# A change to a kernel

A Trainium2 kernel in raw Bass. Each change is traced through the code before it is run; then its result is given, and at the end why.

## The inputs

From the reference program:

~~~python
D_MODEL = 1024
BATCH = 1
SEQ = 1024
DEPTH = 1
DEC_BATCH = 1
DEC_SEQ = 32
PAST_LEN = 1024
CHUNK = 64
D_MIX = D_MODEL
RET_HEADS = 4
RET_DK = 128
RET_DV = 128
HG_HEADS = 4
HG_DK = 128
HG_DV = 128
RET_QK = RET_HEADS * RET_DK
RET_W = RET_HEADS * RET_DV
HG_QK = HG_HEADS * HG_DK
HG_W = HG_HEADS * HG_DV
IN_SIZES = (RET_QK, RET_QK, RET_W, RET_W, HG_QK, HG_QK, HG_W, HG_W)
D_IN = RET_QK * 2 + RET_W * 2 + HG_QK * 2 + HG_W * 2
N_GROUPS = 4
EXP_PER_GROUP = 4
N_EXPERTS = N_GROUPS * EXP_PER_GROUP
TOP_K = 2
D_EXPERT = 512
ROPE_BASE = 10000.0
EPS = 1e-6
kernel_name = "hymba_retention_hgrn2_hmoe_stream_step"
_drawn_inputs = setup_inputs
def setup_inputs(seed: int = 0) -> dict:
    key = jax.random.key(seed)
    ks = jax.random.split(key, 24)
    f32 = jnp.float32
    D = D_MODEL
    n = lambda k, shape, s: jax.random.normal(k, shape, f32) * s
    return {
        'x_prompt': n(ks[0], (BATCH, SEQ, D), 1.0),
        'x_sample': n(ks[1], (DEC_BATCH, DEC_SEQ, D), 1.0),
        'c_prompt': n(ks[2], (BATCH, D), 1.0),
        'c_sample': n(ks[3], (DEC_BATCH, D), 1.0),
        'state_ret': n(ks[4], (DEPTH, DEC_BATCH, RET_HEADS, RET_DK, RET_DV), 1.0),
        'state_hgrn': n(ks[5], (DEPTH, DEC_BATCH, HG_HEADS, HG_DK, HG_DV), 1.0),
        'W_ada': n(ks[6], (DEPTH, D, 6 * D), 0.5 * D ** -0.5),
        'b_ada': n(ks[7], (DEPTH, 6 * D), 0.02),
        'norm1_g': 1.0 + n(ks[8], (DEPTH, D), 0.02),
        'norm2_g': 1.0 + n(ks[9], (DEPTH, D), 0.02),
        'W_in': n(ks[10], (DEPTH, D, D_IN), D ** -0.5),
        'ret_norm_g': 1.0 + n(ks[11], (DEPTH, RET_W), 0.02),
        'hgrn_norm_g': 1.0 + n(ks[12], (DEPTH, HG_W), 0.02),
        'hgrn_lb_logits': n(ks[13], (DEPTH + 1, HG_QK), 0.5),
        'W_out': n(ks[14], (DEPTH, D_MIX, D), D_MIX ** -0.5),
        'W_router_group': n(ks[15], (DEPTH, D, N_GROUPS), D ** -0.5),
        'b_router_group': n(ks[16], (DEPTH, N_GROUPS), 0.01),
        'W_router_expert': n(ks[17], (DEPTH, D, N_EXPERTS), D ** -0.5),
        'b_router_expert': n(ks[18], (DEPTH, N_EXPERTS), 0.01),
        'W_gate_e': n(ks[19], (DEPTH, N_EXPERTS, D, D_EXPERT), D ** -0.5),
        'W_up_e': n(ks[20], (DEPTH, N_EXPERTS, D, D_EXPERT), D ** -0.5),
        'W_down_e': n(ks[21], (DEPTH, N_EXPERTS, D_EXPERT, D), D_EXPERT ** -0.5),
        'final_norm_g': 1.0 + n(ks[22], (D,), 0.02),
    }
def setup_inputs(seed=0):
    import zlib
    import numpy as np
    out = dict(_drawn_inputs(seed))
    spreads = {}
    factors = {'norm1_g': 2.866,
     'norm2_g': 5.837,
     'ret_norm_g': 8.0,
     'hgrn_norm_g': 8.0,
     'b_router_group': 8.0,
     'b_router_expert': 27.949,
     'final_norm_g': 7.836}
    for name, (base, spread) in spreads.items():
        noise = np.random.default_rng([zlib.crc32(name.encode()), seed]).standard_normal(out[name].shape)
        drawn = base * np.exp(spread * noise) if base else spread * noise
        out[name] = __import__('jax').numpy.asarray(drawn.astype(out[name].dtype))
    for name, factor in factors.items():
        out[name] = (out[name] * factor).astype(out[name].dtype)
    return out
~~~

## The kernel

This version passes the check below. Parts that the changes do not touch are left out, as marked.

~~~python
from contextlib import ExitStack
import numpy as np
import concourse.bass as bass
from concourse import mybir
F32 = mybir.dt.float32
F32R = mybir.dt.float32r
I32 = mybir.dt.int32
ALU = mybir.AluOpType
ACT = mybir.ActivationFunctionType
AX = mybir.AxisListType.X
P = 128
D = 1024
KD = D // P
SEQ = 1024
DEC = 32
PAST = 1024
NTOK = SEQ + DEC
NP_T = SEQ // P
NT = NP_T + 1
HEADS = 4
D_IN = 4096
# ... lines 22 to 24 left out
NE = N_GROUPS * PER_GROUP
F = 512
# ... lines 27 to 39 stand in the diff
AT = dict(zip(CONSTS, np.cumsum([0, *CONSTS.values()])[:-1].tolist()))
N_CONST = sum(CONSTS.values())
def width(i):
    return P if i < NP_T else DEC
# ... lines 44 to 74 left out
def allocate(nc, ctx, phase):
    def sb(name, shape, dt=F32):
        return ctx.enter_context(nc.sbuf_tensor(f"{phase}_{name}", shape, dt))
    def ps(name, shape):
        return ctx.enter_context(nc.psum_tensor(f"{phase}_{name}", shape, F32))
    def sem(name):
        return ctx.enter_context(nc.semaphore(f"{phase}_{name}"))
    return sb, ps, sem
def carry(e, idle):
    e.sem_inc(idle, 1)
def f32(ap):
    return ap.bitcast(F32)
def phase_condition(nc, s):
    with ExitStack() as ctx:
        sb, ps, sem = allocate(nc, ctx, "condition")
        rows = sb("rows", [56, P])
        w_ada = sb("w_ada_in", [P, 2, KD, 512])
        xt = sb("xt", [P, 3, D])
        h32 = sb("h32", [P, KD, NTOK])
        mod_row = sb("mod_row", [2, 4, 512])
        mod_col = sb("mod_col", [P, 16, 2])
        gain = sb("gain", [P, KD, 2])
# ... lines 97 to 106 left out
        w_in = [sem(f"w_in{n}") for n in range(2)]
        c_silu, cols_t, cols_done, ct_done = sem("c_silu"), sem("cols_t"), sem("cols_done"), sem("ct_done")
        ms_done, rstd_done, xn_done, xt_done = sem("ms_done"), sem("rstd_done"), sem("xn_done"), sem("xt_done")
        xlow, xhigh = sem("xlow_copied"), sem("xhigh_copied")
# ... lines 111 to 117 stand in the diff
        @block.sync
        def _(sp):
            sp.dma_start(s.consts[:, :], a["consts"]).then_inc(const_in, 16)
            split = [(0, 8, a["c_prompt"][0]), (8, 16, a["c_sample"][0]), (16, 32, a["b_ada"][0, 0:2 * D]),
                     (32, 40, a["norm1_g"][0]), (40, 44, a["hgrn_lb_logits"][0]),
                     (44, 48, a["hgrn_lb_logits"][1]), (48, 52, a["ret_norm_g"][0]),
                     (52, 56, a["hgrn_norm_g"][0])]
            for lo, hi, src in split:
                sp.dma_start(rows[lo:hi, :], src.rearrange("(k p) -> k p", p=P)).then_inc(rows_in, 16)
            w_view = a["W_ada"][0].rearrange("(k p) n -> p k n", p=P)
            for i in range(NT):
                if i >= 3:
                    sp.wait_ge(xt_done, i - 2)
                src = a["x_prompt"][0, i * P:(i + 1) * P, :] if i < NP_T else a["x_sample"][0]
                sp.dma_start(xt[0:width(i), i % 3, :], src).then_inc(x_in[i % 3], 16)
                if i % 2 == 0 and i < 8:
                    b = i // 2
# ... lines 135 to 140 stand in the diff
            act.activation(h32[:, 0:4, i * P:i * P + w], ps_x[2 * (i % 2)][:, :, 0:w], ACT.Copy).then_inc(xlow, 1)
        @block.scalar
        def _(act):
            act.wait_ge(eps_set, 1)
# ... lines 145 to 195 left out
        def _(dve):
# ... lines 197 to 235 left out
            dve.tensor_tensor(mod_col[:, :, :], ps_mod[:, 0:32].rearrange("p (j s) -> p j s", s=2),
                              s.cols[:, 0:16].unsqueeze(2).broadcast_to([P, 16, 2]), ALU.add).then_inc(mod_added, 1)
            dve.wait_ge(mod_added, 1)
            dve.scalar_tensor_tensor(out=gain[:, :, :], in0=mod_col[:, 8:16, :], scalar=1.0,
                                     in1=s.cols[:, 16:24].unsqueeze(2).broadcast_to([P, KD, 2]),
                                     op0=ALU.add, op1=ALU.mult).then_inc(gain_done, 1)
# ... lines 242 to 262 stand in the diff
        hk = sb("hk", [P, NTOK])
# ... lines 264 to 277 left out
        turned = sb("turned", [P, 3, P])
# ... lines 279 to 289 left out
        s_sa = sb("s_sample", [P, 2, P])
        ada_bias = sb("ada_bias", [2, D])
        ada_row = sb("ada_row", [2, D])
        ps_p = [ps(f"ps_proj{n}", [P, 512]) for n in range(2)]
        ps_tr = ps("ps_tr", [P, 4, P])
# ... lines 295 to 298 left out
        ps_ot = ps("ps_ot", [P, 4, P])
        wide = ps_lv[:, 256:384]
        lv = ps_lv[:, 0:(SMALL + 1) * 32].rearrange("p (s l) -> p s l", l=32)
        raw_in = [sem(f"raw_in{n}") for n in range(4)]
        hi_done, lo_done, t_done, t_read = sem("hi_done"), sem("lo_done"), sem("t_done"), sem("t_read")
        proj_done, ada_done, ada_read = sem("proj_done"), sem("ada_done"), sem("ada_read")
        bias_in, ada_out = sem("bias_in"), sem("ada_out")
        f_done, logf_done, hk_done = sem("f_done"), sem("logf_done"), sem("hk_done")
        roped, rot_done, v_done, kdec_done = sem("roped"), sem("rot_done"), sem("v_done"), sem("kdec_done")
        tr_done, qkt_done, qd_done = sem("tr_done"), sem("qkt_done"), sem("qd_done")
# ... lines 309 to 314 left out
            sem("normed_done"))
# ... lines 316 to 322 stand in the diff
                  ah_done, ahc_done, ar_done, o_done, s_done, ms_done, seed_log, seed_done, norm_step,
                  normed_done, kd_copied, ot_done, out_done, *o_stored, sp_stored, ss_stored, ss_in]
# ... lines 325 to 331 stand in the diff
            n["round"] = e.snap(g * 1)
            return n
        @block.sync
# ... lines 335 to 369 stand in the diff
                pool.sem_inc(semaphore, PRIMED)
            pool.memset(a_hg[:, :, :], 0.0).then_inc(cleared, 1)
            with pool.Fori(0, R) as g:
# ... lines 373 to 399 left out
                for i in range(NT + 2):
                    if i >= 2:
                        refine(i - 2)
                    if i < NT:
# ... lines 404 to 418 stand in the diff
                        act.wait_ge(t_done, n[12] + (3 * j + c + 1))
                        if j == 0:
                            if c == 0:
                                act.wait_ge(out_done, n[9])
                            act.activation(log_f[:, at], src, ACT.Sigmoid)
                            last = act.activation(hk[:, at], src, ACT.Sigmoid, scale=-1.0)
                        elif j == 1:
                            last = act.activation(hq[:, at], src, ACT.Copy, scale=SCALE)
# ... lines 427 to 446 stand in the diff
                    act.wait_ge(o_done, n[9] + (i + 1))
# ... lines 448 to 466 left out
                def decays(i):
# ... lines 468 to 474 left out
                    for lo, hi in parts:
# ... lines 476 to 493 stand in the diff
                    if i >= 2:
                        act.wait_ge(roped, n[9] + (i - 1))
                    act.activation(qkv[0:w, b, :], ps_p[b][0:w, :], ACT.Copy).then_inc(v_done, 1)
# ... lines 497 to 506 left out
                for i in range(NT + 2):
                    if i >= 2:
# ... lines 509 to 520 stand in the diff
                        act.wait_ge(out_done, n[9] + (t + 1))
                        dst = s.o_scr.rearrange("(c g p) t -> g p c t", c=2, g=HEADS)
                        act.dma_start(dst[bass.ds(n["round"], 1), :, :, t * P:t * P + w].rearrange("g p c t -> (g p) c t"),
                                      o_out[:, t % 2, :, 0:w]).then_inc(o_stored[t % 2], 16)
                    if i == NT:
# ... lines 526 to 533 stand in the diff
            act.wait_ge(ss_stored, 32 * R + PRIMED)
            act.wait_ge(ada_out, 16 * R + PRIMED)
        @block.tensor
        def _(pe):
            pe.wait_ge(cleared, 1)
            with pe.Fori(0, R) as g:
                n = counts(pe, g)
                def turned_block(j):
                    pe.wait_ge(lo_done, n[8] + (j + 1))
# ... lines 543 to 549 stand in the diff
                        at = pieces[c]
# ... lines 551 to 558 left out
                def project(i, half):
                    w = width(i)
                    out = ps_p[i % 2][0:w, :]
                    if half == 0:
                        if i == 0:
                            pe.wait_ge(lo_done, n[8] + 8)
                            pe.wait_ge(t_read, n[12] + 12)
                        elif i >= 2:
                            pe.wait_ge(v_done, n[9] + (i - 1))
                    for k in range(4 * half, 4 * half + 4):
                        xhi, xlo = s.h_hi[:, k, i * P:i * P + w], s.h_lo[:, k, i * P:i * P + w]
                        whi = w_hi[:, k].rearrange("p u n -> p (u n)")
                        wlo = w_lo[:, k].rearrange("p u n -> p (u n)")
                        pe.matmul(out, xhi, whi, start=(k == 0), stop=False)
                        pe.matmul(out, xhi, wlo, start=False, stop=False)
                        last = pe.matmul(out, xlo, whi, start=False, stop=(k == KD - 1))
                    if half:
                        last.then_inc(proj_done, 1)
                def scores(i):
# ... lines 578 to 596 left out
                    for j in range(w // 32):
                        at = slice(32 * j, 32 * j + 32)
                        for c in range(SMALL):
                            pe.matmul(lv[at, c, :], k_lv[:, 3 + c, at], q_lv[:, 2 + c, at], start=True, stop=True)
# ... lines 601 to 606 stand in the diff
                        carry(pe, idle)
                    pe.matmul(ps_a[0:w, 0:w], k_t[:, 0:w], q_t[:, 0:w], start=True, stop=True).then_inc(ra_done, 1)
                def mix(i):
# ... lines 610 to 632 left out
# ... lines 633 to 695 stand in the diff
# ... lines 696 to 726 left out
                def gated(i):
                    w, b = width(i), i % 2
# ... lines 729 to 734 stand in the diff
                            out=o_out[:, b, c, 0:w], in0=ps_ot[:, c, 0:w], scalar=s.cols[:, bass.ds(col, 1)],
                            in1=gate[:, c, i * P:i * P + w], op0=ALU.mult, op1=ALU.mult)
                    last.then_inc(out_done, 1)
                def scored(i):
                    w, b = width(i), i % 2
                    dve.wait_ge(qkt_done, n[9] + (i + 1))
                    qd = dve.snap(g * P + AT["q_decay"])
                    dve.tensor_tensor(qd_t[:, 0:w], q_t[:, 0:w], s.consts[:, bass.ds(qd, w)], ALU.mult)\
                       .then_inc(qd_done, 1)
                    dve.wait_ge(lv_done, n[9] + (i + 1))
                    dve.wait_ge(ah_done, n[9] + i)
                    mask = s.const("level_mask")[0:w].rearrange("p (s l) -> p s l", l=32)
                    dve.tensor_tensor(masked[0:w], lv[0:w], mask, ALU.mult).then_inc(masked_done, 1)
                    dve.wait_ge(masked_done, n[9] + (i + 1))
                    for j in range(w // 32):
                        at = slice(32 * j, 32 * j + 32)
                        last = dve.tensor_reduce(a_hg[at, b, at], masked[at].rearrange("p s l -> p l s"), AX, ALU.add)
                    last.then_inc(ah_done, 1)
                    dve.wait_ge(ra_done, n[9] + (i + 1))
                    rd = dve.snap(g * P + AT["ret_decay"])
                    dve.tensor_tensor(a_ret[0:w, 0:w], ps_a[0:w, 0:w], s.consts[0:w, bass.ds(rd, w)], ALU.mult)\
                       .then_inc(ar_done, 1)
# ... lines 757 to 766 left out
                def rotary(i):
# ... lines 768 to 778 left out
                    pair = lambda t, half: t[0:w].rearrange("p (c a) d -> p c a d", a=2)[:, :, half, :]
# ... lines 780 to 809 stand in the diff
            src = s.args[name][0, bass.ds(x, 1), rows, half * 256:(half + 1) * 256]
            e.dma_start(dst.rearrange("p (k m n) -> p k m n", k=2, m=2)[:, :, m, :],
                        src.rearrange("e (k p) n -> p (e k) n", p=P)).then_inc(arrived, 16)
    else:
        rows = slice((c - 8) * P, (c - 7) * P)
        for m in range(2):
            at = slice(512 * m, 512 * m + 512)
            src = s.args["W_down_e"][0, bass.ds(x, 1), rows, at]
            e.dma_start(dst[:, at], src.rearrange("e p n -> p (e n)")).then_inc(arrived, 16)
def phase_output(nc, s):
    with ExitStack() as ctx:
        sb, ps, sem = allocate(nc, ctx, "output")
        raw = s.raw
        w_hi = sb("w_hi", [P, KD, D], F32R)
        w_lo = sb("w_lo", [P, KD, D], F32R)
        mod = [sb("mod", [P, 3, D]), raw[:, 3:6]]
        gain = sb("gain", [P, D])
# ... lines 827 to 839 left out
# ... lines 840 to 846 stand in the diff
# ... lines 847 to 849 left out
        ms_done, root_done, rstd_step, scaled, h2_done = (sem("ms_done"), sem("root_done"), sem("rstd_step"),
                                                          sem("scaled"), sem("h2_done"))
        t_done, t_read, l_done, l_read = sem("t_done"), sem("t_read"), sem("l_done"), sem("l_read")
        cleared, list_clear, token_done = sem("cleared"), sem("list_clear"), sem("token_done")
        route, exp_done, both_done, counted = sem("route"), sem("exp_done"), sem("both_done"), sem("counted")
        less_max, slots_done, scattered, prefetched = (sem("less_max"), sem("slots_done"), sem("scattered"),
                                                       sem("prefetched"))
# ... lines 857 to 869 left out
        before = sb("before", [P, NT + 1, NE])
# ... lines 871 to 884 left out
        block = ctx.enter_context(nc.Block())
        a = s.args
# ... lines 887 to 896 stand in the diff
# ... lines 897 to 899 left out
                if i >= 2:
# ... lines 901 to 913 stand in the diff
# ... lines 914 to 917 left out
            sp.dma_start(b_route[:, 0:4], a["b_router_group"].broadcast_to([P, 4])).then_inc(route_in, 16)
# ... lines 919 to 921 left out
            for i in range(NT):
# ... lines 923 to 927 left out
# ... lines 928 to 937 stand in the diff
# ... lines 938 to 957 left out
        def _(act):
# ... lines 959 to 971 left out
            def exponentials(i):
                w = width(i)
                for n in range(2):
# ... lines 975 to 983 stand in the diff
# ... lines 984 to 1057 left out
        def _(dve):
# ... lines 1059 to 1121 left out
                then(dve.memset(t[:, :, :], 0.0))
# ... lines 1123 to 1129 stand in the diff
                                                in1=gain[0:rows, :], op0=ALU.add, op1=ALU.mult)
# ... lines 1131 to 1187 left out
def phase_experts(nc, s):
# ... lines 1189 to 1195 stand in the diff
        x_hi = sb("x_hi", [P, KD, P], F32R)
# ... lines 1197 to 1199 left out
        h_hi = sb("h_hi", [P, KF, P], F32R)
        h_lo = sb("h_lo", [P, KF, P], F32R)
# ... lines 1202 to 1209 left out
        hi_done, lo_done, used = sem("hi_done"), sem("lo_done"), sem("used")
# ... lines 1211 to 1213 left out
        y0_done, y1_done, y_stored, idle = sem("y0_done"), sem("y1_done"), sem("y_stored"), sem("idle")
        block = ctx.enter_context(nc.Block())
# ... lines 1216 to 1229 left out
        def _(sp):
            def load(x, c, wait):
# ... lines 1232 to 1240 stand in the diff
                for c in range(CH):
                    load(x, c, sp.snap(x * CH + (c + 1 - RAW)))
        @block.gpsimd
        def _(pool):
# ... lines 1245 to 1277 left out
        def _(act):
            def split(x, c, t):
                act.wait_ge(raw_in[c % RAW], act.snap(x * 64 + 32 * (c // RAW + 1)) if t is not None
                            else 32 * (c // RAW + 1))
                if t is not None:
                    act.wait_ge(used, act.snap(t * CH + (c + 1)))
                act.activation(w_hi[:, c], raw[:, c % RAW], ACT.Copy).then_inc(hi_done, 1)
# ... lines 1285 to 1288 left out
            def tile(x, t, j, last, last_expert):
# ... lines 1290 to 1310 left out
                act.wait_ge(used, act.snap(t * CH + CH))
# ... lines 1312 to 1317 stand in the diff
            x_high(-1)
# ... lines 1319 to 1322 left out
        def _(dve):
            def split(x, c, first):
                dve.wait_ge(hi_done, c + 1 if first else dve.snap(x * CH + (c + 1)))
                dve.tensor_tensor(w_lo[:, c], raw[:, c % RAW], f32(w_hi[:, c]), ALU.subtract).then_inc(lo_done, 1)
# ... lines 1327 to 1420 left out
        sb, ps, sem = allocate(nc, ctx, "combine")
# ... lines 1422 to 1426 left out
        gain = sb("gain", [P, D])
# ... lines 1428 to 1431 left out
        first_done, summed, gated, added, ms_done, root_done, rstd_done, out_done = (
            sem(n) for n in ("first_done", "summed", "gated", "added", "ms_done", "root_done", "rstd_done",
                             "out_done"))
        stored = sem("stored")
        block = ctx.enter_context(nc.Block())
        @block.sync
        def _(sp):
            for q, rows in ((0, P), (1, DEC)):
                sp.dma_start(gate[0:rows, q], s.mod_scr[q:q + 1, 3 * D:4 * D].broadcast_to([rows, D]))\
                  .then_inc(rows_in, 16)
            sp.dma_start(gain[:, :], s.args["final_norm_g"].unsqueeze(0).broadcast_to([P, D])).then_inc(rows_in, 16)
        @block.gpsimd
        def _(pool):
            for i in range(NT):
                w = width(i)
                if i >= B:
                    pool.wait_ge(summed, i - B + 1)
                for c in range(2):
                    pool.indirect_dma_start(out=y[0:w, i % B, c, :], out_offset=None, in_=s.y_scr[0:SLOTS, :],
                                            in_offset=bass.IndirectOffsetOnAxis(ap=s.slot[0:w, c, i:i + 1], axis=0))\
                        .then_inc(y_in[i % B], 16)
# ... lines 1453 to 1500 left out
def build(nc, args, outs):
    s = Shared()
    s.args, s.outs = args, outs
    with ExitStack() as ctx:
        sb, ps, sem = allocate(nc, ctx, "all")
        s.consts = sb("consts_sb", [P, N_CONST])
        s.eps = sb("eps", [P, 1])
        s.o_scr = nc.dram_tensor("o_scratch", [D, NTOK], F32).ap()
# ... lines 1509 to 1511 left out
        s.y_scr = nc.dram_tensor("y_scratch", [ROWS, D], F32).ap()
# ... lines 1513 to 1518 stand in the diff
            s.cols = sb2("cols", [P, 40])
            s.bound = sb2("bound", [P, 2, HEADS])
            s.h_hi = sb2("h_hi", [P, KD, NTOK], F32R)
            s.h_lo = sb2("h_lo", [P, KD, NTOK], F32R)
# ... lines 1523 to 1534 stand in the diff
        "b_router_group", "W_router_expert", "b_router_expert", "W_gate_e", "W_up_e", "W_down_e", "final_norm_g"]
# ... lines 1536 to 1538 left out
def kernel(**inputs):
# ... lines 1540 to 1543 left out
    for name in [*_INS, "consts"]:
        a = np.ascontiguousarray(constants() if name == "consts" else inputs[name])
        arrays[f"in_{name}_dram"] = a
        args[name] = nc.dram_tensor(f"in_{name}_dram", a.shape, mybir.dt.from_np(a.dtype), kind="ExternalInput").ap()
    for name, shape in _OUTS.items():
        outs[name] = nc.dram_tensor(f"out_{name}_dram", shape, F32, kind="ExternalOutput").ap()
# ... lines 1550 to 1552 left out
~~~

## The check

Each version is built for the chip and then run in the instruction-level simulator with its race detector on. The run must end, and the outputs must be finite and agree with the reference within bounds. A version can fail by a data race, a semaphore race, a deadlock, NaN or inf, wrong values, a read of memory that it has not written, or a refusal by the build. The simulator fills memory that was never written with NaN and refuses most reads of bytes that still belong to an earlier tile.

## Change 1, to the kernel above

~~~diff
--- before.py
+++ after.py
@@ -27,13 +27,15 @@
 KF = F // P
 CHUNKS = 12
 RAW = 6
+W_OUT_AT = (4, 5, 0, 1, 2, 3, 4, 5)
+UNIT_AT = (2560, 2048, 1536, 3584, 0, 512, 1024, 3072)
 SLOTS = 2 * NTOK
 ROWS = SLOTS + NT * P
 PIECE = NTOK // 3
 SCALE = float(np.float32(128.0) ** np.float32(-0.5))
 LEVELS = (64, 32, 16, 8, 4, 2, 1)
 SMALL = 5
-PRIMED = 1
+PRIMED = 4
 CONSTS = dict(ident=P, ones=P, tri=P, cos=NT * 64, sin=NT * 64, ret_decay=HEADS * P, q_decay=HEADS * P,
               level_mask=(SMALL + 1) * 32, k_decay=2 * HEADS, s_decay=2 * HEADS, iota=NE, limits=8,
               place=NE, token=NT)
@@ -111,7 +113,7 @@
         ada_done, ada_copied, mod_t, mod_added, gain_done = (sem("ada_done"), sem("ada_copied"), sem("mod_t"),
                                                              sem("mod_added"), sem("gain_done"))
         h_done, hi_done, lb_exp, lb_step = sem("h_done"), sem("hi_done"), sem("lb_exp"), sem("lb_step")
-        lo_done, root_done, eps_set = sem("lo_done"), sem("root_done"), sem("eps_set")
+        root_done, eps_set, fetched = sem("root_done"), sem("eps_set"), sem("fetched")
         block = ctx.enter_context(nc.Block())
         ident = s.const("ident")
         a = s.args
@@ -135,6 +137,10 @@
                     if b >= 2:
                         sp.wait_ge(ada_done, b - 1)
                     sp.dma_start(w_ada[:, b % 2], w_view[:, :, b * 512:(b + 1) * 512]).then_inc(w_in[b % 2], 16)
+            for u in range(4):
+                sp.dma_start(s.raw[:, u].rearrange("p (k n) -> p k n", k=KD), a["W_in"][0]
+                             .rearrange("(k p) n -> p k n", p=P)[:, :, UNIT_AT[u]:UNIT_AT[u] + P]).then_inc(fetched, 16)
+            sp.wait_ge(fetched, 64)
         def copy_low(act, i):
             w = width(i)
             act.wait_ge(xt_done, i + 1)
@@ -242,21 +248,24 @@
             dve.wait_ge(gain_done, 1)
             dve.wait_ge(xlow, NT)
             dve.wait_ge(xhigh, NT)
-            for k in range(KD + 1):
-                if k < KD:
-                    dve.tensor_scalar(h32[:, k, 0:SEQ], h32[:, k, 0:SEQ], gain[:, k, 0:1], mod_col[:, k, 0:1],
-                                      ALU.mult, ALU.add)
-                    dve.tensor_scalar(h32[:, k, SEQ:NTOK], h32[:, k, SEQ:NTOK], gain[:, k, 1:2],
-                                      mod_col[:, k, 1:2], ALU.mult, ALU.add).then_inc(h_done, 1)
-                if k:
+            for k in range(KD):
+                dve.tensor_scalar(h32[:, k, 0:SEQ], h32[:, k, 0:SEQ], gain[:, k, 0:1], mod_col[:, k, 0:1],
+                                  ALU.mult, ALU.add)
+                dve.tensor_scalar(h32[:, k, SEQ:NTOK], h32[:, k, SEQ:NTOK], gain[:, k, 1:2],
+                                  mod_col[:, k, 1:2], ALU.mult, ALU.add).then_inc(h_done, 1)
+                if k % 2:
                     dve.wait_ge(hi_done, k)
-                    dve.tensor_tensor(s.h_lo[:, k - 1, :], h32[:, k - 1, :], f32(s.h_hi[:, k - 1, :]),
-                                      ALU.subtract).then_inc(lo_done, 1)
+                    dve.tensor_tensor(s.h_lo[:, k - 1, :], h32[:, k - 1, :], f32(s.h_hi[:, k - 1, :]), ALU.subtract)
+        @block.gpsimd
+        def _(pool):
+            for k in range(1, KD, 2):
+                pool.wait_ge(hi_done, k + 1)
+                pool.tensor_tensor(s.h_lo[:, k, :], h32[:, k, :], f32(s.h_hi[:, k, :]), ALU.subtract)
 def phase_mixers(nc, s):
     R = HEADS
     with ExitStack() as ctx:
         sb, ps, sem = allocate(nc, ctx, "mixers")
-        raw = sb("raw", [P, 4, KD, P])
+        raw = s.raw.rearrange("p u (k n) -> p u k n", k=KD)
         w_hi = sb("w_hi", [P, KD, 4, P], F32R)
         w_lo = sb("w_lo", [P, KD, 4, P], F32R)
         log_f = sb("log_f", [P, NTOK])
@@ -316,7 +325,7 @@
         kd_copied, ot_done, out_done = sem("kd_copied"), sem("ot_done"), sem("out_done")
         o_stored = [sem(f"o_stored{n}") for n in range(2)]
         sp_stored, ss_stored, ss_in = sem("sp_stored"), sem("ss_stored"), sem("ss_in")
-        cleared, idle = sem("cleared"), sem("idle")
+        cleared, idle, fetched = sem("cleared"), sem("idle"), sem("fetched")
         primed = [*raw_in, hi_done, lo_done, t_done, t_read, proj_done, ada_done, ada_read, bias_in, ada_out,
                   f_done, logf_done, hk_done, roped, rot_done, v_done, kdec_done, tr_done, qkt_done, qd_done,
                   cum_done, diff_done, abs_done, exp_done, ql_done, kl_done, lv_done, ra_done, masked_done,
@@ -325,7 +334,6 @@
         block = ctx.enter_context(nc.Block())
         a = s.args
         ident = s.const("ident")
-        unit_at = [2560, 2048, 1536, 3584, 0, 512, 1024, 3072]
         pieces = [slice(n * PIECE, (n + 1) * PIECE) for n in range(3)]
         def counts(e, g):
             n = {m: e.snap(g * m + PRIMED) for m in (1, 2, 8, 9, 12, 16, 32, 36, 64, 80)}
@@ -335,35 +343,48 @@
         def _(sp):
             w_in = a["W_in"][0].rearrange("(k p) n -> p k n", p=P)
             w_ada = a["W_ada"][0].rearrange("(k p) n -> p k n", p=P)
+            def load(g, u):
+                if u < 8:
+                    at = nc.s_assert_within(sp.snap(g * P + UNIT_AT[u]), 0, D_IN - P,
+                                            skip_runtime_bounds_check_because="a round is at most the last")
+                    src = w_in[:, :, bass.ds(at, P)]
+                else:
+                    at = sp.snap(g * D + (2 * D + (u - 8) * P))
+                    src = w_ada[:, :, bass.ds(at, P)]
+                if u < 4:
+                    sp.wait_ge(ada_done, sp.snap(g * 8 + (u - 3 + PRIMED)))
+                elif u < 12:
+                    sp.wait_ge(lo_done, sp.snap(g * 8 + (u - 3 + PRIMED)))
+                else:
+                    sp.wait_ge(ada_done, sp.snap(g * 8 + (u - 11 + PRIMED)))
+                carry(sp, idle)
+                sp.dma_start(raw[:, u % 4], src).then_inc(raw_in[u % 4], 16)
+                if u == 8:
+                    head = sp.snap(g * 1)
+                    sp.wait_ge(ss_stored, sp.snap(g * 32 + PRIMED))
+                    carry(sp, idle)
+                    for n, name in enumerate(("state_ret", "state_hgrn")):
+                        sp.dma_start(s_sa[:, n:n + 1, :],
+                                     a[name][0, 0, bass.ds(head, 1)].rearrange("h k v -> k h v"))\
+                          .then_inc(ss_in, 16)
+                    at = sp.snap(g * D + 2 * D)
+                    sp.wait_ge(ada_read, sp.snap(g * 1 + PRIMED))
+                    carry(sp, idle)
+                    sp.dma_start(ada_bias[:, :], a["b_ada"][0:1, bass.ds(at, D)].broadcast_to([2, D]))\
+                      .then_inc(bias_in, 16)
+            for u in range(4):
+                sp.sem_inc(raw_in[u], 16)
             with sp.Fori(0, R) as g:
-                for u in range(16):
-                    if u < 8:
-                        at = sp.snap(g * P + unit_at[u])
-                        src = w_in[:, :, bass.ds(at, P)]
-                    else:
-                        at = sp.snap(g * D + (2 * D + (u - 8) * P))
-                        src = w_ada[:, :, bass.ds(at, P)]
-                    if u < 4:
-                        sp.wait_ge(ada_done, sp.snap(g * 8 + PRIMED))
-                    elif u < 12:
-                        sp.wait_ge(lo_done, sp.snap(g * 8 + (u - 3 + PRIMED)))
-                    else:
-                        sp.wait_ge(ada_done, sp.snap(g * 8 + (u - 11 + PRIMED)))
-                    carry(sp, idle)
-                    sp.dma_start(raw[:, u % 4], src).then_inc(raw_in[u % 4], 16)
-                    if u == 8:
-                        head = sp.snap(g * 1)
-                        sp.wait_ge(ss_stored, sp.snap(g * 32 + PRIMED))
-                        carry(sp, idle)
-                        for n, name in enumerate(("state_ret", "state_hgrn")):
-                            sp.dma_start(s_sa[:, n:n + 1, :],
-                                         a[name][0, 0, bass.ds(head, 1)].rearrange("h k v -> k h v"))\
-                              .then_inc(ss_in, 16)
-                        at = sp.snap(g * D + 2 * D)
-                        sp.wait_ge(ada_read, sp.snap(g * 2 + PRIMED))
-                        carry(sp, idle)
-                        sp.dma_start(ada_bias[:, :], a["b_ada"][0:1, bass.ds(at, D)].broadcast_to([2, D]))\
-                          .then_inc(bias_in, 16)
+                for u in range(4, 16):
+                    load(g, u)
+                with sp.If(g < R - 1):
+                    for u in range(4):
+                        load(g + 1, u)
+            for k in range(6):
+                if k == 2:
+                    sp.wait_ge(ada_done, 8 * R + PRIMED)
+                sp.dma_start(s.raw[:, W_OUT_AT[k]], a["W_out"][0, k * P:(k + 1) * P, :]).then_inc(fetched, 16)
+            sp.wait_ge(fetched, 16 * 6)
         @block.gpsimd
         def _(pool):
             for semaphore in primed:
@@ -404,15 +425,21 @@
                         keys(i)
         @block.scalar
         def _(act):
+            def split(u, raws, before):
+                act.wait_ge(raw_in[u % 4], raws + 16 * (u // 4 + 1))
+                if before is not None:
+                    act.wait_ge(*before)
+                act.activation(w_hi[:, :, u % 4, :], raw[:, u % 4], ACT.Copy).then_inc(hi_done, 1)
+            for u in range(4):
+                split(u, PRIMED, None)
             with act.Fori(0, R) as g:
                 n = counts(act, g)
-                def split(u):
-                    act.wait_ge(raw_in[u % 4], n[64] + 16 * (u // 4 + 1))
-                    if u < 4:
-                        act.wait_ge(proj_done, n[9])
-                    else:
-                        act.wait_ge(t_done, n[12] + 3 * (u - 3))
-                    act.activation(w_hi[:, :, u % 4, :], raw[:, u % 4], ACT.Copy).then_inc(hi_done, 1)
+                def split_here(u):
+                    split(u, n[64], (t_done, n[12] + 3 * (u - 3)))
+                def split_next(units):
+                    with act.If(g < R - 1):
+                        for u in units:
+                            split(u, n[64] + 64, (proj_done, n[9] + 9))
                 def read_block(j):
                     for c in range(3):
                         at, src = pieces[c], ps_p[(3 * j + c) % 2][:, 0:PIECE]
@@ -427,20 +454,16 @@
                         else:
                             last = act.activation(gate[:, j - 2, at], src, ACT.Silu)
                         last.then_inc(t_read, 1)
-                split(0)
-                split(1)
                 read_block(0)
-                split(2)
+                split_here(4)
                 read_block(1)
                 act.wait_ge(f_done, n[1] + 1)
                 act.activation(log_f[:, :], log_f[:, :], ACT.Ln).then_inc(logf_done, 1)
-                split(3)
-                split(4)
+                split_here(5)
                 read_block(2)
-                split(5)
+                split_here(6)
                 read_block(3)
-                split(6)
-                split(7)
+                split_here(7)
                 act.preload_act_table_set("natural_log_exp_and_others")
                 def squares_of(i):
                     w, b = width(i), i % 2
@@ -476,18 +499,21 @@
                         last = act.activation(decay[:, lo:hi, 0:w], decay[:, lo:hi, 0:w], ACT.Exp, scale=-1.0)
                     last.then_inc(exp_done, 1)
                 def copies(i):
-                    w, b = width(i), i % 2
+                    w = width(i)
                     act.wait_ge(tr_done, n[9] + (i + 1))
                     if w == P:
                         act.activation(turned[:, :, :], ps_tr[:, 0:3, :], ACT.Copy).then_inc(qkt_done, 1)
+                    else:
+                        act.activation(turned[:, 0:2, 0:w], ps_tr[:, 0:2, 0:w], ACT.Copy)
+                        act.activation(turned[0:w, 2, :], ps_tr[0:w, 2, :], ACT.Copy).then_inc(qkt_done, 1)
+                def wide_levels(i):
+                    w, b = width(i), i % 2
+                    if w == P:
                         act.wait_ge(masked_done, n[9] + (i + 1))
                         act.activation(a_hg[0:64, b, 64:128], wide[0:64, 64:128], ACT.Copy)
                         act.activation(a_hg[0:32, b, 32:64], wide[0:32, 32:64], ACT.Copy)
                         act.activation(a_hg[64:96, b, 96:128], wide[64:96, 96:128], ACT.Copy)\
                            .then_inc(ahc_done, 1)
-                    else:
-                        act.activation(turned[:, 0:2, 0:w], ps_tr[:, 0:2, 0:w], ACT.Copy)
-                        act.activation(turned[0:w, 2, :], ps_tr[0:w, 2, :], ACT.Copy).then_inc(qkt_done, 1)
                 def values(i):
                     w, b = width(i), i % 2
                     act.wait_ge(proj_done, n[9] + (i + 1))
@@ -509,12 +535,18 @@
                         squares_of(i - 2)
                     if i < NT:
                         decays(i)
+                    if 1 <= i <= NT:
+                        copies(i - 1)
                     if i >= 2:
                         normalise(i - 2)
                     if 1 <= i <= NT:
-                        copies(i - 1)
+                        wide_levels(i - 1)
                     if i < NT:
                         values(i)
+                    if i == NT:
+                        split_next((0,))
+                    if i == NT + 1:
+                        split_next((1,))
                     if i >= 2:
                         t = i - 2
                         w = width(t)
@@ -526,8 +558,9 @@
                         store_states("prompt", NP_T - 1, sp_stored)
                     if i == NT + 1:
                         store_states("sample", NT - 1, ss_stored)
-                        act.wait_ge(ada_read, n[2] + 2)
+                        act.wait_ge(ada_read, n[1] + 1)
                         act.dma_start(s.mod_scr[:, bass.ds(act.snap(g * D), D)], ada_row[:, :]).then_inc(ada_out, 16)
+                        split_next((2, 3))
             act.wait_ge(o_stored[0], 16 * 5 * R + PRIMED)
             act.wait_ge(o_stored[1], 16 * 4 * R + PRIMED)
             act.wait_ge(sp_stored, 32 * R + PRIMED)
@@ -543,7 +576,6 @@
                     for c in range(3):
                         p = 3 * j + c
                         if p == 0:
-                            pe.wait_ge(ada_read, n[2])
                             pe.wait_ge(v_done, n[9])
                         elif p >= 2:
                             pe.wait_ge(t_read, n[12] + (p - 1))
@@ -601,6 +633,8 @@
                         tok = slice(i * P + 32 * j, i * P + 32 * j + 32)
                         last = pe.matmul(lv[at, SMALL, :], hk[:, tok], hq[:, tok], start=True, stop=True)
                     last.then_inc(lv_done, 1)
+                def retention_scores(i):
+                    w = width(i)
                     pe.wait_ge(qkt_done, n[9] + (i + 1))
                     pe.wait_ge(ar_done, n[9] + i)
                     if w < P:
@@ -633,63 +667,63 @@
                     if i:
                         last = pe.matmul(ps_o[0:w, 1, :], q_in[:, b, 0:w], st[:, 1, :], start=False, stop=True)
                     last.then_inc(o_done, 1)
+                def condition(u):
+                    pe.wait_ge(raw_in[u % 4], n[64] + 16 * (u // 4 + 1))
+                    for k in range(KD):
+                        last = pe.matmul(ps_ot[0:2, 2, :], s.cT[:, k, :], raw[:, u % 4, k, :],
+                                         start=(k == 0), stop=(k == KD - 1))
+                    last.then_inc(ada_done, 1)
                 def turn_out(i):
                     w = width(i)
+                    pe.wait_ge(out_done, n[9] + i)
+                    if i < 8:
+                        condition(8 + i)
                     pe.wait_ge(normed_done, n[9] + (i + 1))
-                    pe.wait_ge(out_done, n[9] + i)
                     if w < P:
                         carry(pe, idle)
                     for c in range(2):
                         last = pe.transpose(ps_ot[:, c, 0:w], normed[0:w, c, :], ident[0:w, 0:w])
                     last.then_inc(ot_done, 1)
-                def condition(units):
-                    for u in units:
-                        pe.wait_ge(raw_in[u % 4], n[64] + 16 * (u // 4 + 3))
-                        if u % 4 == 0:
-                            pe.wait_ge(v_done, n[9] + (8 + u // 4))
-                        for k in range(KD):
-                            last = pe.matmul(ps_p[1 - u // 4][0:2, (u % 4) * P:(u % 4 + 1) * P], s.cT[:, k, :],
-                                             raw[:, u % 4, k, :], start=(k == 0), stop=(k == KD - 1))
-                        last.then_inc(ada_done, 1)
                 for j in range(4):
                     turned_block(j)
-                for i in range(NT):
-                    project(i, 0)
+                for i in range(NT + 2):
+                    if i < NT:
+                        project(i, 0)
+                    if 1 <= i <= NT:
+                        scores(i - 1)
                     if i >= 2:
                         turn_out(i - 2)
-                    if i >= 1:
-                        scores(i - 1)
-                    project(i, 1)
-                    if i >= 1:
+                    if 1 <= i <= NT:
+                        retention_scores(i - 1)
+                    if i < NT:
+                        project(i, 1)
+                    if 1 <= i <= NT:
                         mix(i - 1)
-                condition(range(0, 3))
-                turn_out(NT - 2)
-                scores(NT - 1)
-                condition(range(3, 6))
-                mix(NT - 1)
-                condition(range(6, 8))
-                turn_out(NT - 1)
         @block.vector
         def _(dve):
+            def split(u, units):
+                dve.wait_ge(hi_done, units + (u + 1))
+                dve.tensor_tensor(w_lo[:, :, u % 4, :], raw[:, u % 4], f32(w_hi[:, :, u % 4, :]),
+                                  ALU.subtract).then_inc(lo_done, 1)
+            for u in range(4):
+                split(u, PRIMED)
             with dve.Fori(0, R) as g:
                 n = counts(dve, g)
+                def split_next(units):
+                    with dve.If(g < R - 1):
+                        for u in units:
+                            split(u, n[8] + 8)
                 bound_at = lambda c: s.bound[:, c, bass.ds(n["round"], 1)]
-                def split(u):
-                    dve.wait_ge(hi_done, n[8] + (u + 1))
-                    dve.tensor_tensor(w_lo[:, :, u % 4, :], raw[:, u % 4], f32(w_hi[:, :, u % 4, :]),
-                                      ALU.subtract).then_inc(lo_done, 1)
                 dve.wait_ge(kdec_done, n[9])
                 col = dve.snap(g * 2 + AT["k_decay"])
                 dve.tensor_scalar(kd_col[:, :], s.consts[:, bass.ds(col, 2)], 1.0, None, ALU.mult)\
                    .then_inc(kd_copied, 1)
-                split(0)
-                split(1)
                 dve.wait_ge(t_read, n[12] + 3)
                 dve.tensor_scalar(log_f[:, :], log_f[:, :], bound_at(1), bound_at(0), ALU.mult, ALU.add)\
                    .then_inc(f_done, 1)
                 dve.tensor_scalar(hk[:, :], hk[:, :], bound_at(1), None, ALU.mult).then_inc(hk_done, 1)
-                for u in range(2, 8):
-                    split(u)
+                for u in range(4, 8):
+                    split(u, n[8])
                 def state(i):
                     w = width(i)
                     dve.wait_ge(o_done, n[9] + (i + 1))
@@ -729,6 +763,14 @@
                     dve.wait_ge(ot_done, n[9] + (i + 1))
                     use = i // 2
                     dve.wait_ge(o_stored[b], n[80 if b == 0 else 64] + 16 * use)
+                    if i < 8:
+                        if i == 0:
+                            dve.wait_ge(bias_in, n[16] + 16)
+                            dve.wait_ge(ada_out, n[16])
+                        at = slice(i * P, (i + 1) * P)
+                        last = dve.tensor_tensor(ada_row[:, at], ps_ot[0:2, 2, :], ada_bias[:, at], ALU.add)
+                        if i == 7:
+                            last.then_inc(ada_read, 1)
                     for c in range(2):
                         col = dve.snap(g * 1 + (32 + 4 * c))
                         last = dve.scalar_tensor_tensor(
@@ -780,30 +822,23 @@
                     dve.tensor_tensor(rot[0:w, :, 0, :], pair(qk_cos, 0), pair(qk_sin, 1), ALU.subtract)
                     dve.tensor_tensor(rot[0:w, :, 1, :], pair(qk_cos, 1), pair(qk_sin, 0), ALU.add)\
                        .then_inc(rot_done, 1)
-                def conditioned(half):
-                    dve.wait_ge(ada_done, n[8] + (4 * half + 4))
-                    if half == 0:
-                        dve.wait_ge(bias_in, n[16] + 16)
-                        dve.wait_ge(ada_out, n[16])
-                    at = slice(512 * half, 512 * half + 512)
-                    dve.tensor_tensor(ada_row[:, at], ps_p[1 - half][0:2, :], ada_bias[:, at], ALU.add).then_inc(ada_read, 1)
                 for i in range(NT + 2):
                     if i >= 2:
                         state(i - 2)
                     if i < NT:
                         differences(i)
+                    if 1 <= i <= NT:
+                        scored(i - 1)
                     if i >= 2:
                         gated(i - 2)
-                    if 1 <= i <= NT:
-                        scored(i - 1)
                     if i < NT:
                         queries(i)
                         rotary(i)
                     if i == NT:
-                        conditioned(0)
-                conditioned(1)
-def load_chunk(e, s, x, c):
-    dst, arrived = s.raw[:, c % RAW], s.raw_in[c % RAW]
+                        split_next((0,))
+                split_next((1, 2, 3))
+def load_chunk(e, s, x, c, arrived):
+    dst = s.raw[:, c % RAW]
     if c < 8:
         half, rows = c // 4, slice((c % 4) * 256, (c % 4) * 256 + 256)
         for m, name in enumerate(("W_gate_e", "W_up_e")):
@@ -840,7 +875,7 @@
         ps_t = ps("ps_t", [P, KD, P])
         ps_l = ps("ps_l", [P, 512])
         ps_r = ps("ps_r", [P, 512])
-        raw_in = [sem(f"raw_in{n}") for n in range(3)]
+        raw_in = [sem(f"raw_in{n}") for n in range(2)]
         o_in, x_in = sem("o_in"), [sem(f"x_in{n}") for n in range(2)]
         rows_in, route_in = sem("rows_in"), sem("route_in")
         hi_done, lo_done, ohi_done, olo_done = sem("hi_done"), sem("lo_done"), sem("ohi_done"), sem("olo_done")
@@ -887,10 +922,6 @@
         ident = s.const("ident")
         @block.sync
         def _(sp):
-            def w_out(k):
-                if k >= 3:
-                    sp.wait_ge(lo_done, k - 2)
-                sp.dma_start(raw[:, k % 3], a["W_out"][0, k * P:(k + 1) * P, :]).then_inc(raw_in[k % 3], 16)
             def tile_in(i):
                 w = width(i)
                 if i:
@@ -901,13 +932,15 @@
                     sp.wait_ge(added, i - 1)
                 src = a["x_prompt"][0, i * P:(i + 1) * P, :] if i < NP_T else a["x_sample"][0]
                 sp.dma_start(x_old[0:w, i % 2, :], src).then_inc(x_in[i % 2], 16)
-            for k in range(3):
-                w_out(k)
             tile_in(0)
-            for k in range(3, KD):
-                w_out(k)
+            for k in range(6, KD):
+                sp.wait_ge(lo_done, k - 5)
+                sp.dma_start(raw[:, W_OUT_AT[k]], a["W_out"][0, k * P:(k + 1) * P, :])\
+                  .then_inc(raw_in[k - 6], 16)
             tile_in(1)
             for q, rows in ((0, P), (1, DEC)):
+                if q == 1:
+                    sp.wait_ge(lo_done, KD)
                 sp.dma_start(mod[q][0:rows], s.mod_scr[q:q + 1, 0:3 * D].rearrange("o (c d) -> o c d", c=3)
                              .broadcast_to([rows, 3, D])).then_inc(rows_in, 16)
             sp.dma_start(gain[:, :], a["norm2_g"].broadcast_to([P, D])).then_inc(rows_in, 16)
@@ -928,10 +961,9 @@
                 if i == 0:
                     sp.wait_ge(lo_done, KD)
                     for c in range(3):
-                        load_chunk(sp, s, 0, c)
+                        load_chunk(sp, s, 0, c, prefetched)
             sp.wait_ge(h_stored, 16 * NT)
-            for c in range(3):
-                sp.wait_ge(s.raw_in[c], 32)
+            sp.wait_ge(prefetched, 32 * 3)
         @block.gpsimd
         def _(pool):
             pool.memset(no_token[:, :], 0).then_inc(cleared, 1)
@@ -975,9 +1007,10 @@
                     act.wait_ge(less_max, 2 * i + n + 1)
                     act.activation(probs[0:w, n, :], probs[0:w, n, :], ACT.Exp).then_inc(exp_done, 1)
             for k in range(KD):
-                act.wait_ge(raw_in[k % 3], 16 * (k // 3 + 1))
-                act.activation(w_hi[:, k], raw[:, k % 3], ACT.Copy).then_inc(hi_done, 1)
-                if k == 2:
+                if k >= 6:
+                    act.wait_ge(raw_in[k - 6], 16)
+                act.activation(w_hi[:, k], raw[:, W_OUT_AT[k]], ACT.Copy).then_inc(hi_done, 1)
+                if k == 1:
                     o_high(0)
             for i in range(NT):
                 w = width(i)
@@ -1123,7 +1156,7 @@
             dve.tensor_copy(token[:, :], s.const("token")).then_inc(token_done, 1)
             for k in range(KD):
                 dve.wait_ge(hi_done, k + 1)
-                dve.tensor_tensor(w_lo[:, k], raw[:, k % 3], f32(w_hi[:, k]), ALU.subtract).then_inc(lo_done, 1)
+                dve.tensor_tensor(w_lo[:, k], raw[:, W_OUT_AT[k]], f32(w_hi[:, k]), ALU.subtract).then_inc(lo_done, 1)
             dve.wait_ge(rows_in, 48)
             for q, rows in ((0, P), (1, DEC)):
                 last = dve.scalar_tensor_tensor(out=mod[q][0:rows, 2], in0=mod[q][0:rows, 2], scalar=1.0,
@@ -1189,7 +1222,7 @@
     CH = CHUNKS
     with ExitStack() as ctx:
         sb, ps, sem = allocate(nc, ctx, "experts")
-        raw, raw_in = s.raw, s.raw_in
+        raw, raw_in = s.raw, [sem(f"raw_in{n}") for n in range(RAW)]
         w_hi = sb("w_hi", [P, CH, D], F32R)
         w_lo = sb("w_lo", [P, CH, D], F32R)
         x_rows = sb("x_rows", [P, D])
@@ -1232,9 +1265,11 @@
                 sp.wait_ge(lo_done, wait)
                 if not isinstance(wait, int):
                     carry(sp, idle)
-                load_chunk(sp, s, x if isinstance(x, int) else sp.snap(x * 1), c)
+                load_chunk(sp, s, x if isinstance(x, int) else sp.snap(x * 1), c, raw_in[c % RAW])
+            for c in range(3):
+                sp.sem_inc(raw_in[c], 32)
             for c in range(3, RAW):
-                load_chunk(sp, s, 0, c)
+                load_chunk(sp, s, 0, c, raw_in[c])
             for c in range(RAW, CH):
                 load(0, c, c + 1 - RAW)
             with sp.Fori(1, NE) as x:
@@ -1312,6 +1347,7 @@
                 act.wait_ge(y_stored, act.snap(t * 16 + 16))
                 act.activation(y[:, 0:512], ps_y[0][:, :], ACT.Copy).then_inc(y0_done, 1)
                 some(9, CH)
+            act.preload_act_table_set("silu_and_others")
             act.dma_start(lists[:, 0:NE * NT], s.list_scr.rearrange("(p n) o -> p (n o)", p=P)).then_inc(lists_in, 16)
             for c in range(6):
                 split(0, c, None)
@@ -1513,6 +1549,7 @@
         s.slot = sb("slot", [P, 2, NT], I32)
         s.weight = sb("weight", [P, 2, NT])
         s.plan = sb("plan", [1, 96], I32)
+        s.raw = sb("raw", [P, RAW, D])
         with ExitStack() as ctx2:
             sb2, _, _ = allocate(nc, ctx2, "early")
             s.cT = sb2("cT", [P, KD, 2])
@@ -1523,12 +1560,8 @@
             phase_condition(nc, s)
             phase_mixers(nc, s)
         s.x_mid = sb("x_mid", [P, NT, D])
-        with ExitStack() as ctx3:
-            sb3, _, sem3 = allocate(nc, ctx3, "experts_w")
-            s.raw = sb3("raw", [P, RAW, D])
-            s.raw_in = [sem3(f"raw_in{n}") for n in range(RAW)]
-            phase_output(nc, s)
-            phase_experts(nc, s)
+        phase_output(nc, s)
+        phase_experts(nc, s)
         phase_combine(nc, s)
 _INS = ["x_prompt", "x_sample", "c_prompt", "c_sample", "state_ret", "state_hgrn", "W_ada", "b_ada", "norm1_g",
         "norm2_g", "W_in", "ret_norm_g", "hgrn_norm_g", "hgrn_lb_logits", "W_out", "W_router_group",
~~~

### Trace

1. The diff in order, with no judgement yet.
 - Constants: `W_OUT_AT`, `UNIT_AT`, `PRIMED` 1 to 4.
 - Condition phase: `fetched`; four W_in units loaded into `s.raw[:, 0..3]`; odd `h_lo` chunks move to gpsimd; `lo_done` goes.
 - Mixers: `raw` becomes a view of `s.raw`; `load` moves units 0 to 3 of the next round to the end of a round; W_out rows are prefetched.
 - Mixers, scalar and vector: splits hoisted, `split_next` under `If`; `copies` divided, `wide_levels` added; `scored` before `gated`.
 - Mixers, tensor: `scores` divided; `condition` goes into `ps_ot[0:2, 2, :]`, read in `gated`.
 - Output: six W_out chunks arrive early; `raw_in` has two semaphores; `prefetched`.
 - Experts: `raw_in` local, primed by 32; a table preload. Build: `s.raw` is allocated for all phases.

2. Condition phase, `h_lo`. Vector at k=1,3,5,7 waits `hi_done` ≥ k and writes chunks 0,2,4,6. Gpsimd waits `hi_done` ≥ 2,4,6,8 and writes 1,3,5,7. All eight are covered once. Could gpsimd read `h32[:, k]` before vector wrote it? Scalar's `hi_done` has `h_done` behind it, by the names; scalar's lines are left out. The operands are SBUF only, which gpsimd may access.

3. Round 0 units. The sync queue loads columns `UNIT_AT[0..3]` = 2560, 2048, 1536, 3584 and waits `fetched` ≥ 64, the full sum of four DMAs. In mixers, sync then adds 16 to each `raw_in[0..3]`. Scalar waits PRIMED+16 = 20, needing both gpsimd's 4 and sync's 16. No DMA on that slot can help, because unit 4 waits for `lo_done` 5.

4. Can a hoisted wait pass without gpsimd's priming? `hi_done` is raised four times by scalar before its loop. Vector waits 5, 6, 7, 8. Scalar alone reaches 4, and its fifth raise needs `t_done`, hence the tensor engine past `cleared`. So 5 means 4+1. `lo_done` is alike: sync waits 5 for unit 4, and vector alone reaches 4. With PRIMED 1 the first wait would have been ambiguous; with 4 it is not.

5. Slot reuse by `load`, with g=0.
 - Units 4..7 wait `lo_done` 5..8: units 0..3 split.
 - Units 8..11 wait 9..12: units 4..7 split.
 - Units 12..15 wait `ada_done` 5..8: units 8..11 consumed.
 - The next round's units 0..3 use 8+(u-3+4) = 9..12: fifth to eighth conditioning, units 12..15.
 Each slot receives 64 per round; the waits 16, 32, 48, 64 above `n[64]` and +80 for the next round agree. The address at g+1=3 is at most 3584+384 = 3968 = D_IN−P, which is in bounds. The last round skips it, and scalar and vector skip with the same test.

6. Is `w_hi` overwritten while `project` reads it? `split_next` waits `proj_done` n[9]+9, every tile of the round. Vector's `w_lo` write follows `hi_done`, which follows that wait. The next round's `turned_block` then waits `lo_done`. This closes.

7. `condition` in `ps_ot`. `[P, 4, P]` fp32 is exactly one 2 KiB bank. `turn_out(i)` first waits `out_done` n[9]+i, so vector's last read of that bank in `gated(i-1)` is over. The conditioning group of eight matmuls closes before the transposes start. Their start clears bits over the bank but not data, as the Trainium skill says on PSUM, so slice 2 survives. `gated` reads after `ot_done`, raised after both; matmuls complete in program order according to the Trainium skill's TensorE text. The addition has one PSUM input and an SBUF input, both starting at partition 0.

8. `ada_row` and `ada_bias`. Tiles 0..7 write 128 columns each, matching source columns 2D+gD+iP. `ada_read` rises once, at i=7, and the uses became n[1]+1 and g·1. The first write waits `ada_out` n[16] and `bias_in` n[16]+16. Removing the tensor engine's `ada_read` wait leaves `v_done` n[9], which covers `ps_p` now that conditioning no longer writes there.

9. Order for deadlock at a middle trip, i=4. Tensor: project(4,0), scores(3), turn_out(2), retention_scores(3), project(4,1), mix(3). Scalar: copies(3) before normalise(2), then wide_levels(3). Vector: state(2), differences(4), scored(3), gated(2). copies(3) needs `tr_done` from scores(3), ahead of turn_out. turn_out(2) needs normalise(2), which follows copies(3), and out_done of tile 1, given in vector's previous trip. scored(3) needs `ra_done`, behind turn_out(2), with nothing from gated(2). wide_levels(3) needs `masked_done`, raised before the `ra_done` wait. No cycle in the printed waits.

10. End of a round. Scalar at i=9 splits unit 0 of the next round; its load needs the fifth conditioning, in turn_out(4) at trip 6, and `proj_done` 9 at trip 8. Vector's `split_next((0,))` comes after gated(7), which scalar's store awaits. At i=10 gated(8) needs normalise(8), before scalar's split of 1. Units 2 and 3 need the eighth conditioning, turn_out(7). All are available, so sync, scalar and vector advance.

11. `turned` overwritten earlier by copies? `tr_done` of tile i comes after mix(i−1) on the tensor queue, covering its readers there. Vector's reading of `q_t` for `qd_t` precedes mix through `qd_done`, if the left-out lines of mix wait for it; the old placement relied on the same chain. `wide` shares `ps_lv` with `lv`; scalar reads after `masked_done`, and the next tile's scores come after mix. The mix wait on `ahc_done` is in left-out lines that the diff does not alter.

12. W_out. Chunks 0,1 go to slots 4,5, which mixers never use. Chunks 2..5 go to slots 0..3 after `ada_done` 8R+4. `fetched` 96 is the full sum. In output, chunk 6 reuses slot 4 after `lo_done` 1 and chunk 7 slot 5 after 2. `mod[1]` occupies slots 3..5, and its load waits `lo_done` 8. The expert prefetch uses slots 0..2 after the same 8; `prefetched` 96 is three chunks of 32. Experts add 32 to slots 0..2, matching `32 * (c // RAW + 1)`.

13. Space. `s.raw` is 24 KiB for all phases; mixers lose 16, and output and experts lose the same 24. Condition and combine grow by 24. Condition's printed large tensors come to about 189 KiB with raw, under the roughly 208 KiB usable, but the left-out allocations prevent a total.

14. Forecast: no certain fault is found. The riskiest new access is conditioning inside the bank that `gated` reads, closed by `pe.wait_ge(out_done, n[9] + i)` placed ahead of it. What remains is the unseen space in condition and the left-out waits. A pass is expected.

Verdict before the run: it passes the check (chance of passing: 77 in 100).

### Result

The version passed the check.

## Why change 1 passed

A near version failed with a semaphore race:

~~~text
SemaphoreRace: Activation (I-3359) waits for semaphore $182 output_raw_in >= 16, which can be met by SP (I-3189) (incremented it to 16) and also by SP (I-3191) (incremented it to 32): on hardware the wait may pass after either.
~~~

From that version to this one:

~~~diff
--- before.py
+++ after.py
@@ -876,5 +876,5 @@
         ps_l = ps("ps_l", [P, 512])
         ps_r = ps("ps_r", [P, 512])
-        raw_in = sem("raw_in")
+        raw_in = [sem(f"raw_in{n}") for n in range(2)]
         o_in, x_in = sem("o_in"), [sem(f"x_in{n}") for n in range(2)]
         rows_in, route_in = sem("rows_in"), sem("route_in")
@@ -936,5 +936,6 @@
             for k in range(6, KD):
                 sp.wait_ge(lo_done, k - 5)
-                sp.dma_start(raw[:, W_OUT_AT[k]], a["W_out"][0, k * P:(k + 1) * P, :]).then_inc(raw_in, 16)
+                sp.dma_start(raw[:, W_OUT_AT[k]], a["W_out"][0, k * P:(k + 1) * P, :])\
+                  .then_inc(raw_in[k - 6], 16)
             tile_in(1)
             for q, rows in ((0, P), (1, DEC)):
@@ -1008,5 +1009,5 @@
             for k in range(KD):
                 if k >= 6:
-                    act.wait_ge(raw_in, 16 * (k - 5))
+                    act.wait_ge(raw_in[k - 6], 16)
                 act.activation(w_hi[:, k], raw[:, W_OUT_AT[k]], ACT.Copy).then_inc(hi_done, 1)
                 if k == 1:
~~~

The easiest place to break was the reload of W_out chunks 6 and 7 in the output phase. Sync issues chunk 6 after `sp.wait_ge(lo_done, k - 5)` with value 1 and chunk 7 with value 2. Those values report the splits of chunks 0 and 1, so nothing makes chunk 7 wait for chunk 6's data, and both DMAs can be in flight.

The near version put both on one `raw_in`, and scalar waited `16 * (k - 5)`, 16 for chunk 6. The message says `output_raw_in >= 16` can be met by I-3189 or by I-3191; these are likely chunks 6 and 7. The passing version gives each DMA its own semaphore, `.then_inc(raw_in[k - 6], 16)`, and waits `act.wait_ge(raw_in[k - 6], 16)`, so one increment alone can meet each wait.

The rule is the message's. The Trainium skill's DMA page agrees: a count shared by two DMAs in flight can pass before the first has landed. Scalar could then split old bytes of slot 4; not run on a chip.

The kernel before the change was protected by `raw_in[k % 3]` and the wait `lo_done, k - 2`: a slot's next load came after its previous chunk was split. `fetched`, waited at 64 and 96, and `prefetched`, at 96, are safe to share because each wait takes the full sum.

The trace in hindsight. The forecast was right, but no step tested what the near version broke. Step 1 lists "`raw_in` has two semaphores", and step 12 checks slot reuse of chunks 6 and 7 without their arrival waits.

Step 10, "Units 2 and 3 need the eighth conditioning": unit 2 waits 8+(2-3+4) = 11, the seventh conditioning in turn_out(6); unit 3 needs the eighth. The wait on `proj_done` 9 that step 10 gives to unit 0's load is in scalar's split; the load itself waits `ada_done` alone.

Step 13, "about 189 KiB with raw": the large tensors printed (`s.raw`, `w_ada`, `xt`, `h32`, `h_hi`, `h_lo`, `consts_sb`, `mod_row`, `rows`) sum to 190,980 bytes, 186.5 KiB.

Steps 2, 9, 11 and 13 rested partly on left-out lines. The pass settles, for the simulator, their doubts about space, `h32` ordering and mix's waits.

To carry over. When a change lets several DMAs be in flight together, check for each wait whether every increment it does not count is ordered after the wait or after the increments it counts; an increment ordered after neither can be what meets the wait instead, and a semaphore of its own, as here, or a wait for the full sum cures that.
